# A change to a kernel

A Trainium2 kernel in raw Bass for eight cores. Each change is traced through the code before it is run; then its result is given, and at the end why.

## The inputs

From the reference program:

~~~python
D_MODEL = 1024
BATCH = 4
SEQ = 8192
DEPTH = 2
A_WIDTH = D_MODEL // 2
CONV_WIDTH = 3
B_WIDTH = D_MODEL // 2
POOL_WINDOWS = (2, 4, 8, 16)
B_GROUPS = len(POOL_WINDOWS)
B_GROUP_DIM = B_WIDTH // B_GROUPS
EVEN_IN = 4 * A_WIDTH + 2 * B_WIDTH
EVEN_MIX = A_WIDTH + B_WIDTH
C_WIDTH = D_MODEL
C_HEADS = 8
C_HEAD_DIM = C_WIDTH // C_HEADS
CHUNK = 128
ODD_IN = 3 * C_WIDTH
N_EVEN = (DEPTH + 1) // 2
N_ODD = DEPTH // 2
EPS = 1e-6
def setup_inputs(seed: int = 0) -> dict:
    key = jax.random.key(seed)
    ks = jax.random.split(key, 16)
    f32 = jnp.float32
    nrm = lambda k, shape, s: jax.random.normal(k, shape, f32) * s
    return {
        "x": nrm(ks[0], (BATCH, SEQ, D_MODEL), 1.0),
        "pre_norm": 1.0 + nrm(ks[1], (DEPTH, D_MODEL), 0.05),
        "post_norm": 1.0 + nrm(ks[2], (DEPTH, D_MODEL), 0.05),
        "even_w_in": nrm(ks[3], (N_EVEN, D_MODEL, EVEN_IN), D_MODEL ** -0.5),
        "even_conv_w": nrm(ks[4], (N_EVEN, CONV_WIDTH, A_WIDTH), CONV_WIDTH ** -0.5),
        "even_pool_w": nrm(ks[5], (N_EVEN, B_GROUPS, B_GROUP_DIM, B_GROUP_DIM), B_GROUP_DIM ** -0.5),
        "even_pool_scale": 1.0 + nrm(ks[6], (N_EVEN, B_WIDTH), 0.1),
        "even_w_out": nrm(ks[7], (N_EVEN, EVEN_MIX, D_MODEL), EVEN_MIX ** -0.5),
        "odd_w_in": nrm(ks[8], (N_ODD, D_MODEL, ODD_IN), D_MODEL ** -0.5),
        "odd_ln_g": 1.0 + nrm(ks[9], (N_ODD, C_WIDTH), 0.05),
        "odd_ln_b": nrm(ks[10], (N_ODD, C_WIDTH), 0.02),
        "odd_w_s": nrm(ks[11], (N_ODD, C_HEADS, CHUNK, CHUNK), CHUNK ** -0.5),
        "odd_b_s": 1.0 + nrm(ks[12], (N_ODD, C_HEADS, CHUNK), 0.1),
        "odd_w_out": nrm(ks[13], (N_ODD, C_WIDTH, D_MODEL), C_WIDTH ** -0.5),
    }
~~~

## The kernel

This version passes the check below. Parts that the changes do not touch are left out, as marked.

~~~python
import numpy as np
import concourse.bass as bass
import concourse.mybir as mybir
from concourse.bass_utils import run_bass_kernel_spmd
from contextlib import ExitStack
F32 = mybir.dt.float32
BF16 = mybir.dt.bfloat16
AF = mybir.ActivationFunctionType
ALU = mybir.AluOpType
NCORES = 8
D = 1024
T = 512
NT = 8
NB = 2 * NT
HAL = 16
EPS = 1e-6
RD = 1.0 / 32
NA = 112
NA2 = 256
RING = 6
NPE = 2
def layer_of(k):
    return 0 if k < NT else 1
def _order():
    st = [("ldp", 0, 0), ("ldp", 0, 1), ("ldp", 0, 2), ("ldp", 0, 3), ("ldp", -1, 0),
          ("w0", 0, 0), ("sq", 0, 0), ("var", 0, 0), ("sq", 0, 1), ("var", 0, 1), ("w0", 0, 1), ("w0", 0, 3), ("pre", 0, 0), ("pre", 0, 1),
          ("sq", 0, 2), ("var", 0, 2), ("tr", 0, 0), ("sq", 0, 3), ("var", 0, 3), ("tr", 0, 1), ("pre", 0, 2),
          ("pre", 0, 3), ("tr", 0, 2), ("tr", 0, 3), ("w0", 0, 4),
          ("sq", -1, 0), ("var", -1, 0), ("pre", -1, 0), ("wx", 0, 0), ("plw", 0, 0), ("w0", 0, 2), ("wx", 0, 1), ("w0", 0, 6), ("w0", 0, 7),
          ("w0", 0, 5), ("wx", 0, 2), ("w0", 0, 9), ("w0", 0, 10)]
    for k in range(NB):
        p, n = k - 1, k + 1
        last = n == NB
        def nxt(*kinds):
            return [] if last else [(kind, n, i) for kind, i in kinds]
        def prv(*kinds):
            return [] if p < 0 else [(kind, p, i) for kind, i in kinds]
# ... lines 38 to 49 left out
        def out(u):
            return prv(("out", u), ("pvar", u))
        if k == 0:
# ... lines 53 to 56 left out
            st += [("A", 0, 2), ("A", -1, 2), ("sq", 1, 0), ("var", 1, 0), ("conv", 0, 2), ("B", -1, 1), ("B", 0, 1)]
            st += [("sq", 1, 1), ("var", 1, 1), ("fold", 0, 2), ("pre", 1, 0), ("pre", 1, 1)]
            st += [("A", 0, 3), ("sq", 1, 2), ("var", 1, 2), ("A", -1, 3), ("tr", 1, 0), ("tr", 1, 1), ("B", -1, 2)]
            st += [("sq", 1, 3), ("var", 1, 3), ("pre", 1, 2), ("fold", 0, 3), ("pre", 1, 3), ("conv", 0, 3), ("B", 0, 2), ("tr", 1, 2)]
            st += [("tr", 1, 3), ("late", 0, 2), ("B", -1, 3), ("B", 0, 3)]
        elif k == 1:
# ... lines 63 to 65 left out
            st += [("pst", p, 1)] + mid2 + [("B", k, 1)] + nxt(("ssum", 0), ("var", 0), ("sq", 2))
            st += [("A", k, 2)] + nxt(("sq", 3), ("pre", 0), ("pre", 1)) + [("out", p, 2), ("pvar", p, 2), ("conv", k, 2)]
            st += [("pst", p, 2)] + mid3 + nxt(("tr", 0)) + [("B", k, 2)] + nxt(("ssum", 1), ("var", 1), ("tr", 1))
            st += [("A", k, 3)] + nxt(("pre", 2), ("pre", 3), ("tr", 2), ("tr", 3), ("gm", 0))
            st += [("out", p, 3), ("pvar", p, 3), ("conv", k, 3), ("pst", p, 3), ("B", k, 3)]
        elif layer_of(k) == 0:
# ... lines 72 to 74 left out
            st += prv(("pst", 0)) + mid1
            st += [("A", k, 1)] + nxt(("pre", 0), ("pre", 1)) + [("conv", k, 1)]
            st += prv(("out", 1), ("pvar", 1)) + nxt(("sq", 2)) + prv(("pst", 1)) + mid2
            if k == 2:
# ... lines 79 to 83 left out
            st += prv(("out", 2), ("pvar", 2)) + [("conv", k, 2)] + [("setup1", 2, 0), ("setup2", 2, 0)] * (k == 2)
            st += prv(("pst", 2)) + mid3 + nxt(("pre", 2), ("pre", 3)) + [("B", k, 2)]
            if k == NT - 1:
                st += [("wuz", k, h) for h in range(3, 6)]
# ... lines 88 to 93 left out
        elif k == NT:
# ... lines 95 to 100 left out
            st += [("S", k, 2), ("H", k, 2), ("yh", k, 2), ("wout1", k, 2)] + nxt(("ssum", 0), ("var", 0), ("sq", 3))
            st += [("out", p, 2), ("pvar", p, 2)] + nxt(("pre", 0), ("pre", 1)) + [("pst", p, 2)] + mid3 + [("wout1", k, 3)]
            st += [("S", k, 3), ("H", k, 3), ("yh", k, 3)] + nxt(("tr", 0), ("ssum", 1), ("var", 1))
            st += [("S", k, 4), ("H", k, 4), ("yh", k, 4)] + nxt(("tr", 1), ("pre", 2), ("pre", 3))
            st += [("S", k, 5), ("H", k, 5), ("yh", k, 5)] + nxt(("tr", 2))
            st += [("out", p, 3), ("pvar", p, 3)] + nxt(("tr", 3), ("gm", 0)) + [("pst", p, 3)]
            st += [("S", k, 6), ("H", k, 6), ("yh", k, 6)]
            st += [("S", k, 7), ("H", k, 7), ("yh", k, 7)]
        else:
# ... lines 110 to 113 left out
            st += [("V", k, 3), ("vn", k, 3)] + nxt(("ssum", 0), ("var", 0)) + [("out", p, 1), ("pvar", p, 1)]
            st += [("H", k, 0), ("pst", p, 1)] + mid2 + [("S", k, 0), ("yh", k, 0)] + nxt(("pre", 0))
            st += [("S", k, 1), ("H", k, 1), ("yh", k, 1)] + nxt(("pre", 1))
            st += [("S", k, 2), ("H", k, 2), ("yh", k, 2)] + nxt(("tr", 0), ("sq", 2))
            st += [("out", p, 2), ("pvar", p, 2)] + nxt(("tr", 1), ("sq", 3)) + [("pst", p, 2)] + mid3
            st += [("ldr", k, 2), ("ldr", k, 3)] * last
            st += [("S", k, 3), ("H", k, 3), ("yh", k, 3)] + nxt(("ssum", 1), ("var", 1))
            st += [("S", k, 4), ("H", k, 4), ("yh", k, 4)] + nxt(("pre", 2))
            st += [("S", k, 5), ("H", k, 5), ("yh", k, 5)] + nxt(("pre", 3), ("tr", 2))
            st += ([("out", p, 3), ("pvar", p, 3)] + nxt(("tr", 3), ("gm", 0)) + [("pst", p, 3)]) * (not last)
            st += [("S", k, 6), ("H", k, 6), ("yh", k, 6)]
# ... lines 125 to 130 left out
ORDER = _order()
def _numbered(kinds):
    return {s: n + 1 for n, s in enumerate(s for s in ORDER if s[0] in kinds)}
def build_nc():
    TOK = NT * T
# ... lines 136 to 153 left out
    with es:
        def sb(name, shape, dtype):
            return es.enter_context(nc.sbuf_tensor(name, shape, dtype))
        def ps(name, shape, dtype):
            return es.enter_context(nc.psum_tensor(name, shape, dtype))
        def sem(name):
            return es.enter_context(nc.semaphore(name))
# ... lines 161 to 182 left out
        cst = sb("cstA", [128, NA], F32)
# ... lines 184 to 191 left out
        psO = ps("psO", [128, D], F32)
        s_cst, s_blk, s_wst, s_bsb, s_plw = [
            sem(n) for n in ("cst_in", "blk_in", "wst_in", "bsb_in", "plw_in")]
        s_gpo = [sem(f"gpo{l}_in") for l in range(2)]
# ... lines 196 to 236 left out
        nSq, nVar, nPre, nTr, nA, nB, nV, nH, nS, nOut, nSt = [
            _numbered((kind,)) for kind in ("sq", "var", "pre", "tr", "A", "B", "V", "H", "S", "out", "st")]
        realA = {s: n + 1 for n, s in enumerate(s for s in ORDER if s[0] == "A" and s[1] >= 0)}
        realB = {s: n + 1 for n, s in enumerate(s for s in ORDER if s[0] == "B" and s[1] >= 0)}
# ... lines 241 to 256 left out
        def bank(s, part):
            n = number[s, part] % 6
            return psG[n // 2][:, (n % 2) * 512:(n % 2 + 1) * 512]
# ... lines 260 to 271 left out
        def pso(k, u):
            return psO[:, :] if k < NB - 1 or u == 3 else psG[u][:, :]
        @block.sync
        def _(e):
            def ring_free(s):
                n = use[s] - RING
                if n < 0:
                    return
                kind, k, u = uses[n]
                if kind == "ldp":
                    e.wait_ge(a_xs, nPre["pre", k, u])
                    if k < 1:
                        e.wait_ge(d_xs, nPre["pre", k, u])
                else:
                    e.wait_ge(*stored["st", k, u])
            for s in ORDER:
                kind, k, u = s
                if kind in ("ldp", "ldr"):
                    ti = max(k, 0) % NT
                    rows = HAL if k < 0 else 128
                    src = xh_d if k < 0 else (x_d if layer_of(k) == 0 else x1_d)[ti * T + u * 128:ti * T + u * 128 + 128, :]
                    ring_free(s)
                    if layer_of(k) == 1:
                        e.wait_ge(*stored["st", k - NT, u])
                    if s == ("ldp", 1, 0):
                        e.wait_ge(s_w0[6], 16)
                    if s == ("ldp", 1, 2):
                        e.wait_ge(s_w0[9], 16)
                    if parts_of(s) == 1:
                        e.dma_start(out=row(kind, k, u)[0:rows, :], in_=src).then_inc(loaded(kind, k, u)[0], 16)
                    else:
                        for a in range(4):
                            e.dma_start(out=row(kind, k, u)[32 * a:32 * a + 32, :].rearrange("j (g e) -> j g e", g=4),
                                        in_=src[:, 256 * a:256 * a + 256].rearrange("(g j) e -> j g e", j=32)
                                        ).then_inc(loaded(kind, k, u)[0], 16)
                    if s == ("ldp", 0, 1):
                        e.dma_start(out=cst[:, :], in_=cst_d[:, :]).then_inc(s_cst, 16)
                    if s == ("ldp", 1, 3):
                        e.dma_start(out=cst2[:, :], in_=cst2_d[:, :]).then_inc(s_blk, 16)
                        e.wait_ge(s_wo0[1], 16)
                        e.dma_start(out=gpo[:, 0, :], in_=gpo_d[:, 0:D]).then_inc(s_gpo[0], 16)
                    if s == ("ldp", 3, 3):
                        e.dma_start(out=gpo[:, 1, :], in_=gpo_d[:, D:2 * D]).then_inc(s_gpo[1], 16)
                    if s == ("ldp", 2, 3):
                        e.dma_start(out=wm, in_=wst_d[:, :]).then_inc(s_wst, 16)
                        e.dma_start(out=cterm[:, :, :], in_=bsb_d.rearrange("p (h t) -> p h t", h=8)).then_inc(s_bsb, 16)
                elif kind == "st":
                    ti = k % NT
                    dst = (x1_d if layer_of(k) == 0 else out_d)[ti * T + u * 128:ti * T + u * 128 + 128, :]
                    if k < NB - 1:
                        e.wait_ge(g_add, nOut["out", k, u])
                    elif u == 3:
                        for eh in range(2):
                            e.wait_ge(d_to, nOut["out", k, u] + eh)
                            e.dma_start(out=dst[:, eh * 512:(eh + 1) * 512],
                                        in_=row("ldr", k, u)[:, eh * 512:(eh + 1) * 512]).then_inc(stored[s][0], 16)
                        continue
                    else:
                        e.wait_ge(d_to, nOut["out", k, u])
                    e.dma_start(out=dst, in_=row("ldr", k, u)[:, :]).then_inc(stored[s][0], 16)
            for r in range(RING):
                e.wait_ge(s_st[r], 16 * out_of[r])
        @block.tensor
        def _(e):
            def bank_free(s, part):
                n = number[s, part] - 6
                if n >= 0:
                    released(*units[n])
            def released(q, part):
                if part == "ha" or part == "gc":
                    e.wait_ge(d_h, nA[q])
                elif part == "xa":
                    e.wait_ge(a_xa, nA[q])
                elif part == "za":
                    e.wait_ge(a_za, realA[q])
                elif part == "gb":
                    e.wait_ge(d_g, realA[q])
                elif part == "xp":
                    e.wait_ge(a_xp, nB[q])
                elif part == "zp":
                    e.wait_ge(a_zp, realB[q])
                elif part == "f0":
                    e.wait_ge(a_fold, 2 * q[2] + 1)
                elif part == "f1":
                    e.wait_ge(a_fold, 2 * q[2] + 2)
                elif part == "v0":
                    e.wait_ge(a_vn, 2 * nV[q] - 1)
                elif part == "v1":
                    e.wait_ge(a_vn, 2 * nV[q])
                elif part == "z":
                    e.wait_ge(a_zh, nH[q])
                elif part == "u":
                    e.wait_ge(d_uz, nH[q])
                elif part == "s":
                    e.wait_ge(d_sv, nS[q])
                elif part == "t":
                    e.wait_ge(d_hT, nHT[q])
                elif part == "q":
                    e.wait_ge(d_var, nSum1["var", q[1], q[2]])
                elif part == "r0":
                    e.wait_ge(s_cterm, 4)
                elif part == "r1":
                    e.wait_ge(s_cterm, 8)
            def chunk(slot, dst, rhs, ready=None):
                for dk in range(8):
                    if ready is not None:
                        rows_ready(ready, dk)
                    i = e.matmul(out=dst, lhsT=Win[:, slot, dk, :], rhs=rhs[:, dk, :], start=(dk == 0), stop=(dk == 7))
                return i
            def first_half(pair):
                e.wait_ge(d_hT, nHT["tr", 0, 1])
                e.wait_ge(s_w0[pair], 16)
                for i in (2 * pair, 2 * pair + 1):
                    part = parts["A"][i]
                    bank_free(("A", 0, 0), part)
                    chunk(i, bank(("A", 0, 0), part)[:, 0:256], hT[0][:, :, 0:256])
            def rows_ready(k, dk):
                if k >= NPE:
                    e.wait_ge(d_gm, 8 * (k - NPE) + dk + 1)
                elif dk == 0:
                    e.wait_ge(d_hT, nHT["tr", k, 3] - (k == 0))
                elif dk == 4 and k == 0:
                    e.wait_ge(d_hT, nHT["tr", 0, 3])
            def warm(n):
                for _ in range(n):
                    e.matmul(out=psO[:, 0:512], lhsT=vbuf[:, 0, 0:128], rhs=vbuf[:, 0, 0:512], start=True, stop=True)
            e.wait_ge(s_warm, 1)
            for s in ORDER:
                kind, k, j = s
                if kind == "tr" and k < NPE:
                    if k == 0:
                        warm((14, 4, 4, 0)[j])
                    if k == 0 and j == 3:
                        first_half(0)
                    if k == 0 and j == 0:
                        e.wait_ge(s_ident, 1)
                    rows = HAL if k < 0 else 128
                    xi = xs[(nXs["sq", k, j] - 1) % 4]
                    dst = bank(s, "t").bitcast(BF16)
                    e.wait_ge(a_xs, nPre["pre", k, j])
                    if k < 1:
                        e.wait_ge(d_xs, nPre["pre", k, j])
                    bank_free(s, "t")
                    for dk in range(8):
                        i = e.transpose(out=dst[:, dk * 128:dk * 128 + rows], in_=xi[0:rows, dk * 128:(dk + 1) * 128],
                                        identity=identb[0:rows, 0:rows])
                    i.then_inc(p_tr, 1)
                    if k == 0 and j == 3:
                        warm(4)
                        first_half(1)
                elif kind in ("A", "B") and k < 0:
                    e.wait_ge(d_hT, nHT["tr", -1, 0])
                    if kind == "A":
                        bank_free(s, "ha")
                        e.wait_ge(s_w0[3 * j], 16)
                        chunk(6 * j, bank(s, "ha")[:, 0:HAL], hTh)
                        chunk(6 * j + 1, bank(s, "ha")[:, HAL:2 * HAL], hTh).then_inc(p_ch, 1)
                    else:
                        bank_free(s, "xp")
                        e.wait_ge(a_fold, 2 * j + 2)
                        chunk(6 * j + 4, bank(s, "xp")[:, 0:HAL], hTh).then_inc(p_ch, 1)
                elif kind in ("A", "B"):
                    if s == ("A", 0, 0):
                        for i, part in enumerate(parts["A"]):
                            chunk(i, bank(s, part)[:, 256:512], hT[0][:, :, 256:512],
                                  0 if i == 0 else None).then_inc(p_ch, 1)
                        continue
                    for i, part in enumerate(parts[kind]):
                        if k == 0 and i % 2 == 0:
                            e.wait_ge(s_w0[3 * j + (2 if kind == "B" else i // 2)], 16)
                        bank_free(s, part)
                        chunk(6 * j + (4 if kind == "B" else 0) + i, bank(s, part), hT[par(k)],
                              k if s == ("A", k, 0) and i == 0 else None).then_inc(p_ch, 1)
                elif kind == "ssum":
                    if k == NPE and j == 0:
                        e.wait_ge(s_blk, 16)
                    e.wait_ge(a_sq, nSq["sq", k, 2 * j + 1])
                    bank_free(s, "q")
                    e.matmul(out=bank(s, "q")[:, 0:8], lhsT=blk, rhs=c_ss(k, 8 * j, 8 * j + 8), start=True,
                             stop=True).then_inc(p_ss, 1)
                elif kind == "fold":
                    e.wait_ge(s_plw, 16)
                    e.wait_ge(s_wxp[j], 16)
                    for dk in range(8):
                        part = f"f{dk // 4}"
                        if dk % 4 == 0:
                            bank_free(s, part)
                        i = e.matmul(out=bank(s, part)[:, dk % 4 * 128:dk % 4 * 128 + 128],
                                     lhsT=wxp[:, j, dk * 128:(dk + 1) * 128], rhs=plw[:, j, :], start=True, stop=True)
                        if dk % 4 == 3:
                            i.then_inc(p_fold, 1)
                elif kind == "V":
                    if nV[s] == 1:
                        e.wait_ge(s_wv, 64)
                    for eh in range(2):
                        part = f"v{eh}"
                        bank_free(s, part)
                        for dk in range(8):
                            if j == 0 and eh == 0:
                                rows_ready(k, dk)
                            i = e.matmul(out=bank(s, part), lhsT=hT[par(k)][:, dk, j * 128:(j + 1) * 128],
                                         rhs=Wv[:, dk, eh * 512:(eh + 1) * 512], start=(dk == 0), stop=(dk == 7))
                        i.then_inc(p_v, 1)
                elif kind == "H":
                    if k == NT:
                        e.wait_ge(s_wz[j], 16)
                    for i, part in enumerate(("z", "u")):
                        bank_free(s, part)
                        chunk(2 * j + i, bank(s, part), hT[par(k)]).then_inc(p_ch, 1)
                elif kind == "S":
                    bank_free(s, "s")
                    e.wait_ge(a_vn, 2 * nV["V", k, 3])
                    for tt in range(4):
                        i = e.matmul(out=bank(s, "s")[:, tt * 128:(tt + 1) * 128],
                                     lhsT=vbuf[:, tt, j * 128:(j + 1) * 128], rhs=wsT[:, j, :], start=True, stop=True)
                    i.then_inc(p_sv, 1)
                elif kind == "setup1":
                    e.wait_ge(s_ones, 1)
                    e.wait_ge(s_masked, 1)
                    for half in range(2):
                        bank_free(s, f"r{half}")
                        e.matmul(out=bank(s, f"r{half}"), lhsT=onesf[:, :], rhs=wm[:, half * 512:(half + 1) * 512],
                                 start=True, stop=True).then_inc(s_rows, 1)
                elif kind == "out":
                    l = layer_of(k)
                    if k == NB - 1 and j < 3:
                        for b in (2 * j, 2 * j + 1):
                            released(*units[max(n for n in range(len(units)) if n % 6 == b)])
                    elif nOut[s] > 1:
                        e.wait_ge(d_to, nOut["out", NB - 2, 3] if k == NB - 1 else nOut[s] - 1)
                    if l == 0:
                        e.wait_ge(g_ya, realA["A", k, 3])
                        e.wait_ge(d_yb, realB["B", k, 3])
                    else:
                        e.wait_ge(g_yh, nH["H", k, 7])
                    if k in (0, NT):
                        for q in range(4) if l == 0 else ():
                            e.wait_ge(s_wo0[q], 16)
                        if l == 1:
                            e.wait_ge(s_wo1, 64)
                    for eh in range(2):
                        for ck in range(8):
                            i = e.matmul(out=pso(k, j)[:, eh * 512:(eh + 1) * 512],
                                         lhsT=yT[par(k)][:, ck, j * 128:(j + 1) * 128],
                                         rhs=Wout[l][:, ck, eh * 512:(eh + 1) * 512], start=(ck == 0), stop=(ck == 7))
                        if eh == 1 or s == ("out", NB - 1, 3):
                            i.then_inc(p_out, 1)
        @block.scalar
        def _(e):
            e.wait_ge(s_zero, 1)
            e.activation(out=small[:, 281:282], in_=small[:, 280:281], func=AF.Square).then_inc(a_table, 1)
            for s in ORDER:
                kind, k, j = s
                if kind == "sq":
                    rows = HAL if k < 0 else 128
                    e.wait_ge(*loaded("ldp", k, j))
                    q = next((q for q in nXs if nXs[q] == nXs[s] - 4), None)
                    if q is not None and q[1] < NPE:
                        e.wait_ge(p_tr, nTr["tr", q[1], q[2]])
                    elif q is not None:
                        e.wait_ge(d_tr, nTr["tr", q[1], q[2]] - 4 * NPE - 1)
                    if k >= NPE:
                        for g in range(4):
                            i = e.activation(out=xs[(nXs[s] - 1) % 4][:, g * 256:(g + 1) * 256],
                                             in_=row("ldp", k, j)[:, g * 256:(g + 1) * 256], func=AF.Square,
                                             scale=RD, accum_out=c_ss(k, 4 * j + g, 4 * j + g + 1))
                        i.then_inc(a_sq, 1)
                        continue
                    e.activation(out=xs[(nXs[s] - 1) % 4][0:rows, :], in_=row("ldp", k, j)[0:rows, :], func=AF.Square,
                                 scale=RD, accum_out=c_ss(k, j, j + 1)[0:rows, :]).then_inc(a_sq, 1)
                elif kind == "pre":
                    rows = HAL if k < 0 else 128
                    e.wait_ge(g_r, nVar[var_of(k, j)])
                    xi = xs[(nXs["sq", k, j] - 1) % 4]
                    if k >= NPE:
                        for g in range(4):
                            i = e.activation(out=xi.rearrange("p (c g i) -> p c g i", c=8, g=4)[:, :, g, :],
                                             in_=row("ldp", k, j)[:, g * 256:(g + 1) * 256].rearrange(
                                                 "p (c i) -> p c i", c=8),
                                             func=AF.Copy, scale=c_r(k, 4 * j + g, 4 * j + g + 1))
                        i.then_inc(a_xs, 1)
                        continue
                    h = 2 if k < 1 else 4
                    e.activation(out=xi.rearrange("p (c a i) -> p a c i", c=8, a=4)[0:rows, 0:h],
                                 in_=row("ldp", k, j).rearrange("p (a c i) -> p a c i", a=4, c=8)[0:rows, 0:h],
                                 func=AF.Copy, scale=c_r(k, j, j + 1)[0:rows, :]).then_inc(a_xs, 1)
                elif kind == "fold":
                    for half in range(2):
                        e.wait_ge(p_fold, 2 * j + 1 + half)
                        e.activation(out=Win[:, 6 * j + 4, 4 * half:4 * half + 4, :].rearrange("p k n -> p (k n)"),
                                     in_=bank(s, f"f{half}"), func=AF.Copy).then_inc(a_fold, 1)
                elif kind == "A" and k < 0:
                    e.wait_ge(p_ch, nCh[s, "ha"])
                    if nA[s] > 2:
                        e.wait_ge(d_h, nA[s] - 2)
                    e.activation(out=tmpa[nA[s] % 2][:, 0:2], in_=bank(s, "ha")[:, HAL - 2:HAL],
                                 func=AF.Copy).then_inc(a_xa, 1)
                elif kind == "A":
                    e.wait_ge(p_ch, nCh[s, "xa"])
                    if nA[s] > 2:
                        e.wait_ge(d_h, nA[s] - 2)
                    e.activation(out=tmpa[nA[s] % 2][:, :], in_=bank(s, "xa"), func=AF.Copy).then_inc(a_xa, 1)
                    e.wait_ge(p_ch, nCh[s, "za"])
                    if realA[s] > 2:
                        e.wait_ge(g_ya, realA[s] - 2)
                    e.activation(out=tmps[realA[s] % 2][:, :], in_=bank(s, "za"), func=AF.Silu).then_inc(a_za, 1)
                elif kind == "B" and k < 0:
                    e.wait_ge(p_ch, nCh[s, "xp"])
                    e.activation(out=xpbuf[j][:, 0:HAL], in_=bank(s, "xp")[:, 0:HAL], func=AF.Copy).then_inc(a_xp, 1)
                elif kind == "B":
                    e.wait_ge(p_ch, nCh[s, "xp"])
                    if k > 0:
                        e.wait_ge(d_xh, realB["B", k - 1, j])
                    e.activation(out=xpbuf[j][:, HAL:HAL + T], in_=bank(s, "xp"), func=AF.Copy).then_inc(a_xp, 1)
                    e.wait_ge(p_ch, nCh[s, "zp"])
                    if realB[s] > 2:
                        e.wait_ge(d_yb, realB[s] - 2)
                    e.activation(out=tmpz[realB[s] % 2][:, :], in_=bank(s, "zp"), func=AF.Silu).then_inc(a_zp, 1)
                elif kind == "vn":
                    e.wait_ge(d_nm, nV["V", k, j])
                    if k > NT:
                        e.wait_ge(p_sv, nS["S", k - 1, 7])
                    for eh in range(2):
                        e.activation(out=vbuf[:, j, eh * 512:(eh + 1) * 512], in_=bank(("V", k, j), f"v{eh}"),
                                     func=AF.Identity, bias=c_ln(k, j, 16, 17),
                                     scale=c_ln(k, j, 15, 16)).then_inc(a_vn, 1)
                elif kind == "H":
                    e.wait_ge(p_ch, nCh[s, "z"])
                    if nH[s] > 2:
                        e.wait_ge(g_yh, nH[s] - 2)
                    else:
                        e.wait_ge(g_ya, len(realA))
                    e.activation(out=tmph[nH[s] % 2][:, :], in_=bank(s, "z"), func=AF.Silu).then_inc(a_zh, 1)
                elif kind == "out":
                    e.wait_ge(p_out, nOut[s])
                    if k == NB - 1 and j == 3:
                        for eh in range(2):
                            e.wait_ge(p_out, nOut[s] + eh)
                            e.activation(out=vbuf[:, j, eh * 512:(eh + 1) * 512],
                                         in_=pso(k, j)[:, eh * 512:(eh + 1) * 512], func=AF.Square,
                                         scale=RD, accum_out=c_pss(k, j + eh)).then_inc(a_po, 1)
                        continue
                    if k == NB - 1:
                        e.activation(out=vbuf[:, j, :], in_=pso(k, j), func=AF.Square,
                                     scale=RD, accum_out=c_pss(k, j)).then_inc(a_po, 1)
                        continue
                    if nOut[s] > 2:
                        e.wait_ge(g_add, nOut[s] - 2)
                    e.activation(out=tmpo[nOut[s] % 2][:, :], in_=pso(k, j), func=AF.Square,
                                 scale=RD, accum_out=c_pss(k, j)).then_inc(a_po, 1)
        @block.vector
        def _(e):
            nSum = 0
            for s in ORDER:
                kind, k, j = s
                l = layer_of(k)
                if s == ("B", 0, 2):
                    continue
                if kind == "late":
                    kind, s = "B", ("B", k, j)
                if kind == "var" and k >= NPE:
                    lo, hi = vcols(k, j)
                    e.wait_ge(p_ss, 2 * (k - NPE) + j + 1)
                    e.tensor_scalar(out=c_var(k, lo, hi), in0=bank(("ssum", k, j), "q")[:, 0:8], scalar1=EPS,
                                    scalar2=None, op0=ALU.add).then_inc(d_var, 1)
                elif kind == "pre" and k < 1:
                    rows = HAL if k < 0 else 128
                    xi = xs[(nXs["sq", k, j] - 1) % 4]
                    e.wait_ge(g_r, nVar[var_of(k, j)])
                    e.tensor_scalar(out=xi.rearrange("p (c a i) -> p a c i", c=8, a=4)[0:rows, 2:4],
                                    in0=row("ldp", k, j).rearrange("p (a c i) -> p a c i", a=4, c=8)[0:rows, 2:4],
                                    scalar1=c_r(k, j, j + 1)[0:rows, :], scalar2=None, op0=ALU.mult).then_inc(d_xs, 1)
                    if s == ("pre", 0, 0):
                        e.wait_ge(s_cst, 16)
                        e.wait_ge(s_zero, 1)
                        e.reciprocal(out=small[:, 282:346], in_=cst[:, 48:112]).then_inc(s_rcnt, 1)
                elif kind == "tr" and k >= NPE:
                    e.wait_ge(a_xs, nPre["pre", k, j])
                    if k >= 2 and j == 0:
                        e.wait_ge(p_ch, last_chunk[k - 2])
                    e.transpose(out=hT[par(k)][:, :, j * 128:(j + 1) * 128],
                                in_=xs[(nXs["sq", k, j] - 1) % 4].rearrange("p (c t) -> p c t", c=8)).then_inc(d_tr, 1)
                elif kind == "gm":
                    e.wait_ge(d_tr, 4 * (k - NPE + 1))
                    for c in range(8):
                        e.tensor_scalar(out=hT[par(k)][:, c, :], in0=hT[par(k)][:, c, :],
                                        scalar1=cst[:, l * 8 + c:l * 8 + c + 1], scalar2=None,
                                        op0=ALU.mult).then_inc(d_gm, 1)
                elif kind == "tr":
                    rows = HAL if k < 0 else 128
                    dst = hTh[:, :, :] if k < 0 else hT[par(k)][:, :, j * 128:j * 128 + rows]
                    e.wait_ge(p_tr, nTr[s])
                    src = bank(s, "t").bitcast(BF16)
                    if s == ("tr", 0, 3):
                        for c in (0, 4):
                            e.tensor_tensor(out=dst[:, c:c + 4, :],
                                            in0=src.rearrange("p (k t) -> p k t", k=8)[:, c:c + 4, 0:rows],
                                            in1=cst[:, l * 8 + c:l * 8 + c + 4].unsqueeze(2).to_broadcast([128, 4, rows]),
                                            op=ALU.mult).then_inc(d_hT, 1)
                        continue
                    e.tensor_tensor(out=dst, in0=src.rearrange("p (k t) -> p k t", k=8)[:, :, 0:rows],
                                    in1=cst[:, l * 8:(l + 1) * 8].unsqueeze(2).to_broadcast([128, 8, rows]),
                                    op=ALU.mult).then_inc(d_hT, 1)
                elif kind == "A" and k < 0:
                    e.wait_ge(a_xa, nA[s])
                    e.tensor_tensor(out=hbuf[j][:, 0:2], in0=bank(s, "ha")[:, 2 * HAL - 2:2 * HAL],
                                    in1=tmpa[nA[s] % 2][:, 0:2], op=ALU.mult).then_inc(d_h, 1)
                elif kind == "A":
                    b = realA[s] % 2
                    e.wait_ge(a_xa, nA[s])
                    e.wait_ge(p_ch, nCh[s, "gc"])
                    if k > 0:
                        e.wait_ge(g_c0, realA["A", k - 1, j])
                        e.wait_ge(d_c2, realA["A", k - 1, j])
                        e.wait_ge(d_halo, realA["A", k - 1, j])
                    e.tensor_tensor(out=hbuf[j][:, 2:2 + T], in0=bank(s, "gc"), in1=tmpa[nA[s] % 2][:, :],
                                    op=ALU.mult).then_inc(d_h, 1)
                    e.wait_ge(a_za, realA[s])
                    e.wait_ge(p_ch, nCh[s, "gb"])
                    e.tensor_tensor(out=tmps[b][:, :], in0=bank(s, "gb"), in1=tmps[b][:, :],
                                    op=ALU.mult).then_inc(d_g, 1)
                elif kind == "conv":
                    a = ("A", k, j)
                    b = realA[a] % 2
                    e.wait_ge(g_c0, realA[a])
                    e.wait_ge(d_h, nA[a] if k > 0 else max(nA[a], nA["A", -1, j]))
                    e.scalar_tensor_tensor(out=tmpc[b][:, :], in0=hbuf[j][:, 1:1 + T], scalar=cwc(j, 1),
                                           in1=tmpc[b][:, :], op0=ALU.mult, op1=ALU.add).then_inc(d_c1, 1)
                    e.wait_ge(d_c1, realA[a])
                    e.scalar_tensor_tensor(out=tmpc[b][:, :], in0=hbuf[j][:, 2:2 + T], scalar=cwc(j, 2),
                                           in1=tmpc[b][:, :], op0=ALU.mult, op1=ALU.add).then_inc(d_c2, 1)
                    e.tensor_copy(out=hbuf[j][:, 0:2], in_=hbuf[j][:, T:T + 2]).then_inc(d_halo, 1)
                elif kind == "B" and k >= 0:
                    w = 16 >> j
                    b = realB[s] % 2
                    src, ws, n = xpbuf[j], 1, 0
                    e.wait_ge(a_xp, nB[s])
                    if realB[s] > 1:
                        e.wait_ge(d_xh, realB[s] - 1)
                        e.wait_ge(d_yb, realB[s] - 1)
                    while ws < w:
                        lo, hi = HAL - (w - 2 * ws), HAL + T
                        dst = tmpw[n % 2]
                        if n:
                            e.wait_ge(d_sum, nSum)
                        e.tensor_tensor(out=dst[:, lo:hi], in0=src[:, lo:hi], in1=src[:, lo - ws:hi - ws],
                                        op=ALU.add).then_inc(d_sum, 1)
                        nSum += 1
                        src, ws, n = dst, 2 * ws, n + 1
                    e.wait_ge(d_sum, nSum)
                    pooled = tmpw[n % 2][:, HAL:HAL + T]
                    e.scalar_tensor_tensor(out=pooled, in0=src[:, HAL:HAL + T], scalar=1.0 / w,
                                           in1=xpbuf[j][:, HAL:HAL + T], op0=ALU.mult,
                                           op1=ALU.subtract).then_inc(d_pool, 1)
                    if k == 0:
                        t16 = edge[:, j * HAL:(j + 1) * HAL]
                        e.wait_ge(s_rcnt, 1)
                        e.tensor_tensor(out=t16, in0=src[:, HAL:2 * HAL], in1=rcnt(j), op=ALU.mult).then_inc(d_edge, 1)
                        e.wait_ge(d_edge, 2 * j + 1)
                        e.wait_ge(d_pool, realB[s])
                        e.tensor_tensor(out=pooled[:, 0:HAL], in0=t16, in1=xpbuf[j][:, HAL:2 * HAL],
                                        op=ALU.subtract).then_inc(d_edge, 1)
                        e.wait_ge(d_edge, 2 * j + 2)
                    e.tensor_copy(out=xpbuf[j][:, 0:HAL], in_=xpbuf[j][:, T:T + HAL]).then_inc(d_xh, 1)
                    e.wait_ge(a_zp, realB[s])
                    e.wait_ge(d_pool, realB[s])
                    if k >= 2:
                        e.wait_ge(p_out, nOut["out", k - 2, 3])
                    e.scalar_tensor_tensor(out=yT[par(k)][:, 7 - j, :], in0=pooled, scalar=pscl(j), in1=tmpz[b][:, :],
                                           op0=ALU.mult, op1=ALU.mult).then_inc(d_yb, 1)
                elif kind == "V":
                    for eh in range(2):
                        e.wait_ge(p_v, 2 * nV[s] - 1 + eh)
                        e.bn_stats(out=c_ln(k, j, eh * 6, eh * 6 + 6), in_=bank(s, f"v{eh}")).then_inc(d_bn, 1)
                    e.wait_ge(d_bn, 2 * nV[s])
                    e.bn_aggr(out=c_ln(k, j, 12, 14), in_=c_ln(k, j, 0, 12)).then_inc(d_agg, 1)
                    e.wait_ge(d_agg, nV[s])
                    e.tensor_scalar(out=c_ln(k, j, 14, 15), in0=c_ln(k, j, 13, 14), scalar1=EPS, scalar2=None,
                                    op0=ALU.add).then_inc(d_lnv, 1)
                elif kind == "vn":
                    e.wait_ge(g_lr, nV["V", k, j])
                    e.scalar_tensor_tensor(out=c_ln(k, j, 16, 17), in0=c_ln(k, j, 12, 13), scalar=-1.0,
                                           in1=c_ln(k, j, 15, 16), op0=ALU.mult, op1=ALU.mult).then_inc(d_nm, 1)
                elif kind == "H":
                    b = nH[s] % 2
                    e.wait_ge(p_ch, nCh[s, "u"])
                    e.wait_ge(a_zh, nH[s])
                    e.tensor_tensor(out=tmph[b][:, :], in0=bank(s, "u"), in1=tmph[b][:, :],
                                    op=ALU.mult).then_inc(d_uz, 1)
                elif kind == "S":
                    b = nS[s] % 2
                    e.wait_ge(p_sv, nS[s])
                    if nS[s] == 1:
                        e.wait_ge(s_cterm, 8)
                    if nS[s] > 2:
                        e.wait_ge(g_yh, nS[s] - 2)
                    e.scalar_tensor_tensor(out=tmpv[b][:, :].rearrange("p (c t) -> p c t", c=4),
                                           in0=bank(s, "s").rearrange("p (c t) -> p c t", c=4), scalar=lngc(j),
                                           in1=cterm[:, j, :].unsqueeze(1).to_broadcast([128, 4, 128]), op0=ALU.mult,
                                           op1=ALU.add).then_inc(d_sv, 1)
                elif kind == "mask":
                    wmh = wm.rearrange("p (h t) -> p h t", h=8)
                    e.wait_ge(s_blk, 16)
                    e.wait_ge(s_wst, 16)
                    e.tensor_tensor(out=wmh, in0=wmh, in1=maskv.unsqueeze(1).to_broadcast([128, 8, 128]),
                                    op=ALU.mult).then_inc(s_masked, 1)
                    e.wait_ge(s_masked, 1)
                    e.tensor_copy(out=wsT[:, :, :], in_=wmh).then_inc(s_masked, 1)
                elif kind == "setup2":
                    e.wait_ge(s_bsb, 16)
                    for h in range(8):
                        e.wait_ge(s_rows, 1 + h // 4)
                        rs = bank(("setup1", 2, 0), f"r{h // 4}")
                        e.scalar_tensor_tensor(out=cterm[:, h, :], in0=rs[:, (h % 4) * 128:(h % 4 + 1) * 128],
                                               scalar=lnbc(h), in1=cterm[:, h, :], op0=ALU.mult,
                                               op1=ALU.add).then_inc(s_cterm, 1)
                elif kind == "pvar" and k == NB - 1 and j == 3:
                    n = nOut["out", k, j]
                    tmp = tmpo[n % 2]
                    x_in = row("ldr", k, j)
                    half = lambda eh: slice(eh * 512, (eh + 1) * 512)
                    e.wait_ge(d_to, n - 2)
                    for eh in range(2):
# ... lines 795 to 942 left out
def _host_consts2():
    c = np.zeros((128, NA2), np.float32)
    s = np.arange(128)
    c[:, 0:128] = (s[:, None] <= s[None, :]).astype(np.float32)
    c[:, 128:256] = (s[:, None] % 32 == s[None, :] % 32).astype(np.float32)
    return c
def _chunks(w, order):
    c = w.reshape(8, 128, w.shape[1] // 128, 128).transpose(2, 1, 0, 3)
    return np.ascontiguousarray(c[order])
PLACES = np.arange(D).reshape(4, 8, 32).transpose(1, 0, 2).reshape(D)
_NC_CACHE = {}
def kernel(**inputs):
# ... lines 955 to 959 left out
    TOK = NT * T
# ... lines 961 to 990 left out
~~~

## The check

Each version is built for the chip and then run in the instruction-level simulator with its race detector on. The run must end, and the outputs must be finite and agree with the reference within bounds. A version can fail by a data race, a semaphore race, a deadlock, NaN or inf, wrong values, a read of memory that it has not written, or a refusal by the build. The simulator fills memory that was never written with NaN and refuses most reads of bytes that still belong to an earlier tile.

## Change 1, to the kernel above

~~~diff
--- before.py
+++ after.py
@@ -400,8 +400,8 @@
                 kind, k, j = s
                 if kind == "tr" and k < NPE:
                     if k == 0:
-                        warm((14, 4, 4, 0)[j])
-                    if k == 0 and j == 3:
+                        warm((14, 0, 4, 0)[j])
+                    if k == 0 and j == 2:
                         first_half(0)
                     if k == 0 and j == 0:
                         e.wait_ge(s_ident, 1)
@@ -641,7 +641,7 @@
                     e.tensor_scalar(out=xi.rearrange("p (c a i) -> p a c i", c=8, a=4)[0:rows, 2:4],
                                     in0=row("ldp", k, j).rearrange("p (a c i) -> p a c i", a=4, c=8)[0:rows, 2:4],
                                     scalar1=c_r(k, j, j + 1)[0:rows, :], scalar2=None, op0=ALU.mult).then_inc(d_xs, 1)
-                    if s == ("pre", 0, 0):
+                    if s == ("pre", 0, 3):
                         e.wait_ge(s_cst, 16)
                         e.wait_ge(s_zero, 1)
                         e.reciprocal(out=small[:, 282:346], in_=cst[:, 48:112]).then_inc(s_rcnt, 1)
~~~

### Trace

1. Hunks in order, without judgement.
   - Hunk 1, tensor engine, `tr` with k == 0: the `warm` counts become `(14, 0, 4, 0)`, so four dummy matmuls into `psO[:, 0:512]` vanish at j = 1. `first_half(0)` moves from j == 3 to j == 2. It touches `d_hT`, `s_w0[0]`, two psG banks and `hT[0][:, :, 0:256]`.
   - Hunk 2, vector engine: the block `wait_ge(s_cst, 16)`, `wait_ge(s_zero, 1)` and `reciprocal(...)` moves from `("pre", 0, 0)` to `("pre", 0, 3)`. It touches `cst`, `small[:, 282:346]`, `s_cst`, `s_zero` and `s_rcnt`.

2. The removed `warm` call. `warm` issues matmuls with `start=True, stop=True` and no increment, so no semaphore count changes. `psO` is later overwritten by `out` matmuls whose first pass has `start=(ck == 0)`, and nothing reads the dummy result. This part closes.

3. Does `first_half(0)` at j = 2 read a finished `hT[0]`? It reads columns 0:256, written by the vector engine at `tr` (0,0) as 0:128 and (0,1) as 128:256. It waits `e.wait_ge(d_hT, nHT["tr", 0, 1])`. The PE transposes for (0,0) and (0,1) stand earlier in the same queue and increment `p_tr`, so that wait can be met without (0,2). Columns 256:512 are not read. This closes.

4. Can `first_half(0)` block on its banks? `bank_free` looks six units back. The first four printed PE units are `tr` (0,0) to (0,3). If the A parts follow directly, their numbers are 4 and 5 and no wait arises. Numbers 6 or 7 would wait for (0,0) or (0,1), already issued. Only number 8 would wait for (0,2), which now comes later. The numbering and the start of the k = 0 order are left out, so no deadlock is established here.

5. Does the early half spoil its later half? `("A", 0, 0)` writes `[:, 256:512]` of the same banks after both `first_half` calls in PE order. The Trainium skill's PSUM page says that `first_mm` clears bits over the bank but not data, so the finished columns 0:256 stay. `first_half(1)` remains after `tr` (0,3). This closes.

6. Does the moved reciprocal still precede its readers? The vector reader at `B`, k = 0 waits `e.wait_ge(s_rcnt, 1)`; `pre` (0,3) is in the prologue, ahead of every `B`. The source `cst[:, 48:112]` is read after the `s_cst` wait in the moved block, and the 64-column shapes agree. This closes for the reciprocal itself.

7. What else did the old `s_cst` wait protect? The printed vector order is `pre` (0,0), `pre` (0,1), `tr` (0,0), `tr` (0,1), `pre` (0,2), `pre` (0,3), `tr` (0,2), `tr` (0,3). The vector `tr` branch for k < NPE does only `e.wait_ge(p_tr, nTr[s])` and then reads `in1=cst[:, l * 8:(l + 1) * 8]`, with l = 0: columns 0:8. Before, `pre` (0,0) had waited for `s_cst` = 16 ahead of all four. Now `tr` (0,0) and `tr` (0,1) read `cst` before the wait at `pre` (0,3).

8. Could another chain order that read? The writer is sync's `e.dma_start(out=cst[:, :], in_=cst_d[:, :]).then_inc(s_cst, 16)`, issued after `ldp` (0,1). `p_tr` follows `a_xs`, `d_xs`, `s_ident` and bank waits; `a_xs` follows `g_r`; the squares follow `loaded("ldp", ...)`. None is an increment by the `cst` DMA. Having `ldp` (0,1) complete proves nothing about a later DMA: the Trainium skill's DMA page says DMAs through the same engine or queue are not ordered, and only the full completion count shows landing. The producer of `g_r` is left out; the printed lines give its variance path no use of `cst`.

9. Follow the consequence. For (0,0), the DMA write of `cst` columns 0:8 and the vector read have no ordering edge. With late data, the product in `hT[0][:, :, 0:128]` would use unwritten bytes; with early data the values are right but the pair is still unordered. `tr` (0,1) has the same gap, while (0,2) and (0,3) follow the wait.

10. Weighing. The unordered read of `cst` by vector `tr` (0,0) exists on every schedule. An actual read of unwritten bytes would need a late DMA, and the small load is issued long before the squares, scaling and transposes finish. The bank wait of step 4 is only an unsettled possibility. The forecast is a report by the race detector on `cst`, between the sync DMA and the vector multiply.

Verdict before the run: it fails with a data race (chance of passing: 5 in 100).

### Result

The version failed with a data race.

~~~text
RaceCondition: Single-core race (core 0)
READ(cstA) without proper synchronization with prior op WRITE(cstA) that updates cst_in to 16, but this READ only waited on cst_in >= 0. The prior op is SDMA packets on HWDGE queue of SP (qSPDynamicHW) engines 0,1,2,3,4,5,6,7,8,9,10,11,12,13,14,15 (#2 on engine 0).
Prior Instruction I-48 :  SP DMACopy out=[dt.float32@cstA_set:[[112, 128], [1, 112]]] in=[dt.float32@cst_set:[[112, 128], [1, 112]]] queue=qSPDynamicHW mode=Copy oob_is_err=True cce_op=AluOpType.bypass single_packet=False ant_dge_precooked=True  update:S[cst_in]+=16
Current Instruction I-7853 : DVE TensorTensor out=[dt.bfloat16@hT0_set:[[4096, 128], [512, 8], [1, 128]]] in=[dt.bfloat16@psG0_set:[[2048, 128], [1, 1024]], dt.float32@cstA_set:[[112, 128], [1, 8], [0, 128]]] op=AluOpType.mult  update:S[dve_hT]++1
~~~

## Trying a fix

Step 7 found this fault. I-7853 is its vector multiply in the `tr` branch, reading `cstA`; I-48 is the DMA that takes `cst_in` to 16. The read waited for 0. `tr` (0,0) needs its own `s_cst` wait, which also covers later vector reads while the reciprocal stays moved.

~~~diff
--- before.py
+++ after.py
@@ -662,4 +662,6 @@
                     dst = hTh[:, :, :] if k < 0 else hT[par(k)][:, :, j * 128:j * 128 + rows]
                     e.wait_ge(p_tr, nTr[s])
+                    if s == ("tr", 0, 0):
+                        e.wait_ge(s_cst, 16)
                     src = bank(s, "t").bitcast(BF16)
                     if s == ("tr", 0, 3):
~~~

The first vector read of `cst` now follows the full count of 16, and the later `tr` reads follow it in the same stream. Sync issues that DMA after `ldp` (0,1) without needing any transpose, so the wait closes no cycle. Two risks remain: the unsettled bank numbers for the earlier `first_half(0)`, and a left-out reader on another engine that leaned on the old wait. Both look unlikely. Chance of passing: 90 in 100.

The patched version passed the check.

The run confirms that a wait for the load at `("tr", 0, 0)` closes the race, with both moves of the change and the dropped `warm` call kept; the patched version was not run on a chip. The patch cures the fault and gives up nothing of the change. The wait left at `("pre", 0, 3)` is now redundant, since the same vector stream has already passed the new one. No hunk was tested alone.

## Why change 1 failed

The deciding rule is in the Trainium skill's DMA page: only the full semaphore increment shows that data landed. Before the change, `e.wait_ge(s_cst, 16)` at `("pre", 0, 0)` stood ahead of every vector `tr`, so a wait written for the reciprocal also protected these multiplies. A chip could multiply by stale `cst` bytes if the load were late; not run.

The trace in hindsight. The forecast was right, and by the true cause. Step 7 decided it, by walking the printed vector order and finding two multiplies ahead of the moved wait; step 8 rightly denied that another chain stands in for `s_cst`.

Step 4 rested on left-out lines, the unit numbering and the start of the k = 0 order. The failing result does not settle it, but the patched version does: it leaves the tensor hunk as it was and passes, so the earlier `first_half(0)` neither deadlocks nor races there. Step 8 also left the producer of `g_r` open; the message confirms that no chain carried the load to the reader.

To carry over. When a wait is moved later on an engine's queue, list every read or write of the loaded buffer between its old and new place, not just the instruction moved with it, and every read or write on another engine that is ordered through an increment made in that stretch. Check that each is still ordered after a wait for the load's full count, on its own engine or through increments of an engine that has waited.
